# A change to a kernel

A Trainium2 kernel in Tile. Each change is traced through the code before it is run; then its result is given, and at the end why.

## The inputs

From the reference program:

~~~python
D_MODEL = 1024
BATCH = 1
SEQ = 512
DEPTH = 2
GRID_W = 64
CTX_LEN = 256
N_MIXERS = 4
MIX_CONV = 0
MIX_POOL = 1
MIX_MLA = 2
MIX_CHUNK = 3
BRANCH = D_MODEL
EPS = 1e-6
CONV_WIDTH = 31
POOL_WINDOWS = (2, 4, 8, 16)
POOL_GROUP = BRANCH // len(POOL_WINDOWS)
MLA_HEADS = D_MODEL // 128
MLA_NOPE = 128
MLA_ROPE = 64
MLA_V = 128
MLA_Q_RANK = 3 * D_MODEL // 8
MLA_KV_RANK = D_MODEL // 4
MLA_KVC = MLA_KV_RANK + MLA_ROPE
MLA_SCALE = (MLA_NOPE + MLA_ROPE) ** -0.5
ROPE_THETA = 10000.0
Q_BLOCK = 128
CHUNK = 128
CHUNK_GROUPS = 8
CHUNK_GC = BRANCH // CHUNK_GROUPS
DEPTH_2 = 1
SB_HEADS = 16
SB_HEAD_DIM = 64
SB_WIDTH = SB_HEADS * SB_HEAD_DIM
RET_HEADS = 4
RET_QK_DIM = 256
RET_V_DIM = 2 * RET_QK_DIM
RET_QK_WIDTH = RET_HEADS * RET_QK_DIM
RET_V_WIDTH = RET_HEADS * RET_V_DIM
N_BRANCH = 2
BLOCK = 128
D_FF = -(-8 * D_MODEL // (3 * 256)) * 256
ROPE_BASE = 10000.0
N_MOD = 6
IN_WIDTH = 3 * SB_WIDTH + 2 * RET_QK_WIDTH + 2 * RET_V_WIDTH + N_BRANCH * D_MODEL
def setup_inputs(seed=0):
    out = dict(first_inputs(seed))
    for name, value in second_inputs(seed + 1).items():
        if name != "x":
            out[name + "_2"] = value
    return out
def setup_inputs(seed=0):
    import zlib
    import numpy as np
    out = dict(_drawn_inputs(seed))
    spreads = {}
    factors = {'norm_g': 3.2,
     'b_mod': 5.792,
     'cv_db': 8.0,
     'cv_ln_g': 7.122,
     'cv_ln_b': 8.0,
     'pl_scale': 5.311,
     'g_norm1_2': 13.561,
     'b_branch_2': 62.926,
     'g_norm2_2': 13.07,
     'g_final_2': 8.145}
    for name, (base, spread) in spreads.items():
        noise = np.random.default_rng([zlib.crc32(name.encode()), seed]).standard_normal(out[name].shape)
        drawn = base * np.exp(spread * noise) if base else spread * noise
        out[name] = jnp.asarray(drawn.astype(out[name].dtype))
    for name, factor in factors.items():
        out[name] = (out[name] * factor).astype(out[name].dtype)
    return out
~~~

## The kernel

This version passes the check below. Parts that the changes do not touch are left out, as marked.

~~~python
import re
from contextlib import ExitStack
import numpy as np
import concourse.bass as bass
from concourse import mybir
from concourse._compat import with_exitstack
F32 = mybir.dt.float32
F32R = mybir.dt.float32r
AF = mybir.ActivationFunctionType
ALU = mybir.AluOpType
P = 128
T = 512
D = 1024
KC = D // P
DFF = 2816
NF = DFF // P
TAPS = 31
HALO = TAPS // 2
EPS = 1e-6
WINDOWS = (2, 4, 8, 16)
RET_HEADS = 4
BIG = -float(2.0 ** 100)
WIDE = T + 2 * 16
GB = 8
VEC = {}
# ... lines 26 to 33 left out
NVEC, NHEAD = _n, VEC["dw"]
def of(name, pairs):
    return [(name, k, m) for k, m in pairs]
def blocks_m_major(ms, ks):
    return [(k, m) for m in ms for k in ks]
def blocks_k_major(ms, ks):
    return [(k, m) for k in ks for m in ms]
HAND = {getattr(mybir.EngineType, e) for e in ("Activation", "Pool", "DVE", "PE")}
ON_DVE, ON_POOL, ON_PE = (0, 2), (1,), (3, 4, 5, 6, 7)
PLAN = (
    "v g p g l12 e g e p e l4 e p e v g bGG x12 v p e v e bAG v e v bGG e v2 g p2 g c3G p e g e g l13 bVG bVG p l5 "
    "e p bVG p v e bVG v2 x13 e p l6 bVG e l14 e bGV p bGG v e bGG v bGG p g v e p e c4V e bGG x14 l7 v bVV e g p "
    "bGG e bGG g p l15 v e2 v p g bAG x15 bGV g e l16 bVG v p2 e bAG p g p2 bGG p e v bGG e c5V l17 v2 p g x16 bVA "
    "e v x17 e bAG e v2 e bAG v bGG v bVG l18 p2 v e2 bGV e v x18 p e bAG c6V v bVG e p v2 p bGV p l19 bAG e2 c0V e "
    "g c7V x19 c2G l20 c1V l21 s x20 s g l22 x22 s g x21 z0V z1G g l23 y0GAV x23 z2G z3G y1GAV m y3GAV z5G y2GVV "
    "z7G z6G y5GAG m z4V g m y4GVV g m y7GAV m g y6VVG g m m g"
).split()
WAIT = {"v": 1, "q": 1, "k": 1, "min": 2, "max": 1, "split": 2, "exp": 3, "out": 0}
START = "FFSFFFSFFF"
STEP = "WOSFFF"
ON = {"sp": "VVV", "aa": "AVA"}
K8 = range(KC)
CV_FIRST = [0, 8, 1, 9, 2, 10, 3, 11]
CV_REST = [int(t[1:]) for t in PLAN if t[0] == "l"]
TAIL = blocks_k_major(range(6), K8) + blocks_m_major((6, 7), K8)
GRP = [(k, 2 * g + m) for g in range(4) for m in range(2) for k in (2 * g, 2 * g + 1)]
SBQ, SBK, SBV, RQ, RK, RV, RG, BRS, BRR = 0, 8, 16, 24, 32, 40, 56, 72, 80
def wide(base, n=4):
    return [(k, base + i) for k in K8 for i in range(n)]
SB_ORDER = "q0 k0 q1 k1 v0 q2 k2 q3 k3 v1 q4 k4 q5 k5 v2 q6 k6 q7 k7 v3".split()
def in2(name, i):
    if name == "v":
        return wide(SBV + 2 * i, 2)
    if name in "qk":
        return blocks_m_major(((SBQ if name == "q" else SBK) + i,), K8)
    if name == "rqk":
        return blocks_m_major((RQ + 2 * i, RQ + 2 * i + 1, RK + 2 * i, RK + 2 * i + 1), K8)
    if name == "rv":
        return wide(RV + 4 * i)
    if name == "rg":
        return blocks_m_major(range(RG + 4 * i, RG + 4 * i + 4), K8)
    return blocks_m_major(range(BRS, BRS + 16), K8)
BLOCKS = of("cv_w_in", blocks_k_major(CV_FIRST, K8) + blocks_m_major(CV_REST, K8)) + of("cv_w_out", TAIL)
BLOCKS += of("pl_w_in", blocks_m_major(range(16), K8)) + of("pl_w_grp", GRP) + of("pl_w_out", TAIL)
for _w in SB_ORDER:
    BLOCKS += of("w_in_2", in2(_w[0], int(_w[1:])))
for _h in range(RET_HEADS):
    if _h == 0:
        BLOCKS += of("w_in_2", in2("rqk", 0) + in2("rg", 0) + in2("rv", 0))
        BLOCKS += of("w_proj_sb_2", blocks_m_major(K8, K8))
    else:
        BLOCKS += of("w_in_2", in2("rv", _h) + in2("rg", _h))
    BLOCKS += of("w_in_2", in2("rqk", _h + 1) if _h + 1 < RET_HEADS else in2("br", 0))
    BLOCKS += of("w_proj_ret_2", blocks_m_major(K8, range(4 * _h, 4 * _h + 4)))
BLOCKS += of("w_out_2", TAIL)
for _i in range(NF):
    BLOCKS += of("w_ffn_in_2", blocks_m_major((_i, NF + _i), K8))
BLOCKS += of("w_ffn_out_2", blocks_m_major(range(8), range(NF)))
LEAD = 2
CROSS = {1: (4, 0, 3, 1, 5, 3, 4), 2: (4, 2, 5, 2, 7, 4, 2), 3: (4, 0, 3, 1, 5, 3, 2)}
@with_exitstack
def body(ctx: ExitStack, tc, ap, out):
    nc = tc.nc
    PS = bass.MemoryType.PSUM
    const = ctx.enter_context(tc.tile_pool(name="const", bufs=1))
    wst = ctx.enter_context(tc.tile_pool(name="wst", bufs=3))
    gst = ctx.enter_context(tc.tile_pool(name="gst", bufs=2))
    wsp = ctx.enter_context(tc.tile_pool(name="wsp", bufs=3))
    hp = ctx.enter_context(tc.tile_pool(name="hp", bufs=16))
    tiny = ctx.enter_context(tc.tile_pool(name="tiny", bufs=4))
    psm = ctx.enter_context(tc.tile_pool(name="psm", bufs=2, space=PS))
    psr = ctx.enter_context(tc.tile_pool(name="psr", bufs=2, space=PS))
    uid = [0]
    def nm(p):
        uid[0] += 1
        return f"{p}{uid[0]}"
    class Phase:
        def __init__(self, name, bufs):
            self.stack, self.name = ExitStack(), name
            self.pool = {}
            for t, n in bufs.items():
                kw = {"space": PS} if t in "zd" else {}
                n = n[0] if isinstance(n, tuple) else n
                self.pool[t] = self.stack.enter_context(tc.tile_pool(name=f"{name}_{t}", bufs=n, reuse_waits="tile", **kw))
        def close(self):
            self.stack.close()
    phase = [Phase("A", {"y": 4, "e": 14, "p": 2, "dg": 6, "v": 2, "c": 10, "a": 20, "z": 2, "d": 2})]
    def at(tag="a", dt=F32, n=T):
        return phase[0].pool[tag].tile([P, n], dt, tag=tag, name=nm(tag))
    def ht():
        return hp.tile([P, T], F32R, tag="h", name=nm("h"))
    def pm():
        return psm.tile([P, T], F32, tag="m", name=nm("m"))
    def pz():
        return at("z")
    def pd():
        return at("d")
    def pr():
        return psr.tile([P, T], F32, tag="r", name=nm("r"))
    def f(x):
        return x.bitcast(F32)
    mm = nc.tensor.matmul
    V, A, G = nc.vector, nc.scalar, nc.gpsimd
    HALF = (slice(0, 64), slice(64, 128))
    vec = const.tile([P, NVEC], F32, name="vec")
    crow = gst.tile([P, D], F32, tag="g", name="crow")[0:1, :]
    ident = const.tile([P, P], F32, name="ident")
    x = []
    with tc.high_priority(offset=20000):
        for k in range(KC):
            t = const.tile([P, T], F32, name=nm("x"))
            nc.sync.dma_start(out=t, in_=ap["xt"][k])
            x.append(t)
            if k == 0:
                nc.sync.dma_start(out=crow, in_=ap["c"])
        nc.sync.dma_start(out=vec[:, 0:NHEAD], in_=ap["vec"][:, 0:NHEAD])
        nc.sync.dma_start(out=ident, in_=ap["cst"][:, 0:P])
    def vc(name, i, n=1):
        return vec[:, VEC[name] + i:VEC[name] + i + n]
    def silu_c(name):
        t = const.tile([P, D], F32, tag="cb", name=nm("cb"))
        nc.sync.dma_start(out=t, in_=ap[name].broadcast_to((P, D)))
        A.activation(out=t, in_=t, func=AF.Silu)
        return t
    cb = []
    cstr = const.tile([P, 4 * P], F32R, name="cstr")
    identr, tri, upper, mask = (cstr[:, i * P:(i + 1) * P] for i in range(4))
    ones1 = const.tile([P, 1], F32, name="ones1")
    V.memset(ones1, 1.0)
    avg = const.tile([P, P], F32, name="avg")
    V.memset(avg, 1.0 / P)
    halfn = const.tile([P, 4], F32, name="halfn")
    V.memset(halfn, -0.5)
    mod = const.tile([P, 96], F32, name="mod")
    b1 = const.tile([P, 32], F32, name="b1")
    def bias_of(j):
        if j < 24:
            return b1[:, j - 8:j - 7] if 8 <= j < 16 else vc("b_mod0", j)
        if j < 48:
            j -= 24
            return b1[:, j:j + 1] if 8 <= j < 16 else vc("b_mod1", j)
        j -= 48
        if 8 <= j < 16:
            return b1[:, j + 8:j + 9]
        if 32 <= j < 40:
            return b1[:, j - 8:j - 7]
        return vc("b_ada", j)
    done, pace = [0], [0]
    def gemv():
        i = done[0]
        if i >= 96:
            return
        done[0] += 1
        if i == 48:
            cb.append(silu_c("c_2"))
        j = MOD_ORDER[i]
        with tc.high_priority(offset=3000):
            t = gst.tile([P, D], F32, tag="g", name=nm("gw"))
            nc.sync.dma_start(out=t, in_=ap["wmod"][j])
        product = V.tensor_tensor_reduce(
            out=t, in0=t, in1=cb[-1], scale=1.0, scalar=bias_of(j),
            op0=ALU.mult, op1=ALU.add, accum_out=mod[:, j:j + 1])
        tc.keep_in_program_order(product)
    def need(n):
        while done[0] < n:
            gemv()
    at_block, loaded, fetched, groups, lead, ahead = [0], [0], [], {}, [LEAD], [0]
    def fetch(n):
        while len(fetched) <= min(n, len(BLOCKS) // GB - 1):
            w = wst.tile([P, GB * P], F32, tag="w", name=nm("w"))
            with tc.high_priority(offset=3000):
                nc.sync.dma_start(out=w, in_=ap["weights"][len(fetched)])
            fetched.append(w)
    def group(g, engs=None):
        for _ in group_steps(g, engs):
            pass
        return groups[g]
    def group_steps(g, engs=None):
        while loaded[0] <= min(max(g, min(g + lead[0], at_block[0] // GB + 2)), len(BLOCKS) // GB - 1):
            n = loaded[0]
            loaded[0] += 1
            for _ in range(pace[0]):
                gemv()
            fetch(n + ahead[0])
            w, fetched[n] = fetched[n], None
            hi = wsp.tile([P, GB * P], F32R, tag="hi", name=nm("whi"))
            lo = wsp.tile([P, GB * P], F32R, tag="lo", name=nm("wlo"))
            A.copy(out=hi, in_=w)
            yield
            es = engs or (V if n else G,)
            for e, i in zip(es, range(0, GB * P, GB * P // len(es))):
                part = slice(i, i + GB * P // len(es))
                e.tensor_tensor(out=lo[:, part], in0=w[:, part], in1=f(hi[:, part]), op=ALU.subtract)
            groups[n] = hi, lo
            del w
    def block(i, n=1):
        g, r = divmod(at_block[0] + i, GB)
        hi, lo = group(g)
        return hi[:, r * P:(r + n) * P], lo[:, r * P:(r + n) * P]
    def mm3(o, l, r, first, last):
        mm(o, l[0], r[0], start=first, stop=False)
        mm(o, l[0], r[1], start=False, stop=False)
        mm(o, l[1], r[0], start=False, stop=last)
    def cols(hl, a, b):
        return hl[0][:, a:b], hl[1][:, a:b]
    turn = [0]
    def acc():
        turn[0] += 1
        return pm() if turn[0] % 2 else pz()
    def lin(src, ms, kn, evac, halves=False, acc=acc):
        if not halves:
            for m in ms:
                o = acc()
                for k in range(kn):
                    mm3(o, block(0), src[k], k == 0, k == kn - 1)
                    at_block[0] += 1
                evac(m, o, 0, T)
            return
        for a in (0, T // 2):
            b = a + T // 2
            for i, m in enumerate(ms):
                o = acc()
                for k in range(kn):
                    mm3(o[:, a:b], block(i * kn + k), cols(src[k], a, b), k == 0, k == kn - 1)
                evac(m, o, a, b)
        at_block[0] += len(ms) * kn
    def lin_k_steps(src, ms, kn, evac, banks=None):
        for k in range(kn):
            hi, lo = src(k) if callable(src) else src[k]
            ws = [block(i) for i in range(len(ms))]
            if k == 0:
                of = banks or (pm, pm, pz, pz, pd, pd, pr, pr)
                os = [of[i]() for i in range(len(ms))]
            if k == kn - 1:
                for o, w in zip(os, ws):
                    mm3(o, w, (hi, lo), False, True)
            else:
                for o, w in zip(os, ws):
                    mm(o, w[0], hi, start=k == 0, stop=False)
                    mm(o, w[1], hi, start=False, stop=False)
                for o, w in zip(os, ws):
                    mm(o, w[0], lo, start=False, stop=False)
            at_block[0] += len(ms)
            yield
        for i, m in enumerate(ms):
            evac(m, os[i], 0, T)
    def lin_k(*args):
        for _ in lin_k_steps(*args):
            pass
    def split(src, scale=None, into=None, tag="a"):
        hi, lo = into or (at(tag, F32R), at(tag, F32R))
        if scale is None:
            A.copy(out=hi, in_=src)
            V.tensor_sub(out=lo, in0=src, in1=f(hi))
        else:
            A.mul(out=hi, in_=src, mul=scale)
            V.scalar_tensor_tensor(out=lo, in0=src, scalar=scale, in1=f(hi), op0=ALU.mult, op1=ALU.subtract)
        return hi, lo
    def split_in(t, a=0, b=T, into=None, eng=None, n=T, tag="a"):
        hi, lo = into or (at(tag, F32R, n), at(tag, F32R, n))
        V.tensor_copy(out=hi[:, a:b], in_=t[:, a:b])
        (eng or V).tensor_tensor(out=lo[:, a:b], in0=t[:, a:b], in1=f(hi[:, a:b]), op=ALU.subtract)
        return hi, lo
    class Stat:
        def __init__(self, eng):
            self.n, self.acc, self.eng = 0, None, eng
        def add(self, t):
            self.n += 1
            if self.n == 1:
                self.acc = t
                return
            n = self.acc
            self.eng.tensor_tensor(out=n, in0=self.acc, in1=t, op=ALU.add)
    def colsum(ps, c0, tiles, a, b, first=True, last=True):
        for i, t in enumerate(tiles):
            for j in range(a // P, b // P):
                start = first and i == 0 and j == a // P
                mm(ps[:, c0 + j:c0 + j + 1], t[:, j * P:(j + 1) * P], ones1, start=start, stop=last and i == len(tiles) - 1, skip_group_check=True)
    def bcast(ps, r, a, b):
        for j in range(a // P, b // P):
            mm(ps[:, j * P:(j + 1) * P], r[:, j:j + 1].to_broadcast([P, P]), ident, start=True, stop=True)
    def rsqrt_steps(c, sq, n, a, b, rb, begun=False):
        j0, j1 = a // P, b // P
        colsum(c, 0, sq, a, b, not begun)
        yield
        v = tiny.tile([P, 4], F32, tag="v", name=nm("v"))
        V.tensor_scalar(out=v[:, j0:j1], in0=c[:, j0:j1], scalar1=1.0 / n, scalar2=EPS, op0=ALU.mult, op1=ALU.add)
        r = tiny.tile([P, 4], F32, tag="r", name=nm("r"))
        G.tensor_tensor(out=r[:, j0:j1], in0=v[:, j0:j1], in1=halfn[:, j0:j1], op=ALU.pow)
        yield
        bcast(rb, r, a, b)
    class Norm:
        def __init__(self, gcol, shcol, tag, eng=G, n=6):
            self.g, self.sh, self.tag = gcol, shcol, tag
            self.sum, self.n = Stat(eng), n
            self.late, self.tail = [], {}
            self.h = {}
        def chunk(self, m, a, b):
            if m < self.n:
                t = at(self.tag)
                A.activation(out=t, in_=x[m], func=AF.Square)
                if m >= 3 and self.n == 6:
                    self.late.append(t)
                else:
                    self.sum.add(t)
                return
            if m not in self.tail:
                self.tail[m] = at(self.tag)
            A.activation(out=self.tail[m][:, a:b], in_=x[m][:, a:b], func=AF.Square)
        def sum_half(self, m, a, b):
            V.tensor_tensor(out=self.sum.acc[:, a:b], in0=self.sum.acc[:, a:b], in1=self.tail[m][:, a:b], op=ALU.add)
        def sum_late(self):
            for t in self.late[1:] + [self.sum.acc]:
                V.tensor_tensor(out=self.late[0], in0=self.late[0], in1=t, op=ALU.add)
            self.sum.acc = self.late[0]
        def steps(self, a, b, early=False):
            if a == 0:
                self.sums, self.rb = pr(), pr()
            if early:
                colsum(self.sums, 0, [self.sum.acc], a, b, last=False)
                yield
            yield from rsqrt_steps(self.sums, [self.sum.acc] * (not early) + [self.tail[KC - 1]], D, a, b, self.rb, early)
        def stat(self, a, b):
            for _ in self.steps(a, b):
                pass
        def make_steps(self, k, a, b, pool=False):
# ... lines 360 to 363 left out
            V.scalar_tensor_tensor(out=t, in0=x[k][:, a:b], scalar=self.g(k), in1=self.rb[:, a:b], op0=ALU.mult, op1=ALU.mult)
            A.activation(out=hi[:, a:b], in_=t, func=AF.Identity, bias=self.sh(k))
            if pool:
                A.activation(out=t, in_=t, func=AF.Identity, bias=self.sh(k))
            yield
            if pool:
# ... lines 370 to 372 left out
        def make(self, *args):
            for _ in self.make_steps(*args):
                pass
        def makes(self, a, b):
            last = iter(())
            for k in range(KC):
                work = self.make_steps(k, a, b, k % 2)
                next(work)
                next(last, 0)
                last = work
                yield
            next(last, 0)
            yield
    geff = const.tile([P, 32], F32, name="geff")
    def make_geff(i, gname, sccol, k0=0, n=8):
        V.tensor_tensor(out=geff[:, 8 * i + k0:8 * i + k0 + n], in0=vc(gname, k0, n), in1=mod[:, sccol + k0:sccol + k0 + n], op=ALU.mult)
    NE = 64 * len(ON_PE)
    dwr, dwl = at("a", F32R, NE), at("a", F32, NE)
    dws = f(dwr), dwl
    diag = const.tile([P, P // 2], F32, name="diag")
    def taps():
        A.copy(out=dwr, in_=vc("dwe", 0, NE))
        V.tensor_sub(out=dwl, in0=vc("dwe", 0, NE), in1=f(dwr))
        V.tensor_tensor(out=diag, in0=ident[:, 0:P // 2], in1=ident[:, P // 2:P], op=ALU.add)
# ... lines 397 to 426 left out
    WY = T + 2 * HALO
    H2 = T // 2
    WE = H2 + 16
# ... lines 430 to 433 left out
    def tap(i, j):
        c = VEC["dw"] + i * TAPS + j
        return vec[:, c:c + 1]
    def conv_vector(chunks):
        ys = [ytile.pop(i) for i in chunks]
        for i in chunks:
            cv[i] = at("d")
        for j in range(TAPS):
            for y, i in zip(ys, chunks):
                if j == 0:
                    V.tensor_scalar(out=cv[i], in0=y[:, 0:T], scalar1=tap(i, 0), scalar2=vc("db", i), op0=ALU.mult, op1=ALU.add)
                else:
                    V.scalar_tensor_tensor(out=cv[i], in0=y[:, j:j + T], scalar=tap(i, j), in1=cv[i], op0=ALU.mult, op1=ALU.add)
            yield
    def conv_pool(i):
        y, o = ytile.pop(i), at("v")
        A.activation(out=o, in_=y[:, 0:T], func=AF.Identity, scale=tap(i, 0), bias=vc("db", i))
        for j in range(1, TAPS):
            p = at("p")
            A.mul(out=p, in_=y[:, j:j + T], mul=tap(i, j))
            G.tensor_tensor(out=o, in0=o, in1=p, op=ALU.add)
            if j == TAPS - 1:
                cv[i] = o
            yield
    def conv_tensor(i):
        ys, o = ytile.pop(i), pz()
        for g in range(2):
            for n in range(4):
                dg = early.pop(0)
                for j in range(4):
                    q = 15 - 4 * n - j
                    r = ys[g][0][:, q:q + H2], ys[g][1][:, q:q + H2]
                    mm3(o[:, g * H2:(g + 1) * H2], cols(dg, j * P, j * P + P), r, q == 15 and g == 0, q == 0 and g == 1)
                if g == 1 and n == 3:
                    cv[i] = o
                yield
    def conv_end(i, eng):
        v = cv.pop(i)
        if not shift:
            c = v
            if i not in ON_POOL:
                c = at("c")
                A.copy(out=c, in_=v)
            m = pr()
            mm(m, avg, c, start=True, stop=True)
            s = at("a")
# ... lines 480 to 492 left out
        q = at("v" if to_sum else "c")
        A.activation(out=q, in_=t, func=AF.Square)
        if not to_sum:
            to_sum.extend((t, q))
# ... lines 497 to 503 left out
    def ev_in(m, o, a, b):
# ... lines 505 to 507 left out
        if m < 16:
            i = m - 8
            s = at()
            A.activation(out=s, in_=o, func=AF.Sigmoid)
            v = pending.pop(i)
            if i in ON_PE:
# ... lines 514 to 528 left out
        t = at()
        A.activation(out=t, in_=o, func=AF.Silu)
        pending[m] = t
    def chain(make, chunks):
        for i in chunks:
            yield from make(i)
    def layer_stats():
        st = pr()
        colsum(st, 0, to_sum[:1], 0, T)
        colsum(st, 4, to_sum[1:], 0, T)
        yield
        mean = tiny.tile([P, 4], F32, tag="v", name=nm("mean"))
        V.tensor_scalar(out=mean, in0=st[:, 0:4], scalar1=1.0 / D, scalar2=None, op0=ALU.mult)
        msq = tiny.tile([P, 4], F32, tag="v2", name=nm("msq"))
        V.tensor_tensor(out=msq, in0=mean, in1=mean, op=ALU.mult)
        var = tiny.tile([P, 4], F32, tag="v3", name=nm("var"))
        V.scalar_tensor_tensor(out=var, in0=st[:, 4:8], scalar=1.0 / D, in1=msq, op0=ALU.mult, op1=ALU.subtract)
        V.tensor_scalar(out=var, in0=var, scalar1=EPS, scalar2=None, op0=ALU.add)
        rl = tiny.tile([P, 4], F32, tag="r", name=nm("rl"))
        G.tensor_tensor(out=rl, in0=var, in1=halfn, op=ALU.pow)
        mr = tiny.tile([P, 4], F32, tag="r2", name=nm("mr"))
        V.scalar_tensor_tensor(out=mr, in0=mean, scalar=-1.0, in1=rl, op0=ALU.mult, op1=ALU.mult)
        yield
        ln.extend((pr(), pr()))
        bcast(ln[0], rl, 0, T)
        bcast(ln[1], mr, 0, T)
        ln.append(at("c"))
        A.copy(out=ln[2], in_=ln[0])
# ... lines 557 to 559 left out
    def z_norm(k, eng):
        rb, mb, rs = ln
        t = yc[k]
        eng.tensor_tensor(out=t, in0=t, in1=rb if eng is V else rs, op=ALU.mult)
        V.tensor_tensor(out=t, in0=t, in1=mb, op=ALU.add)
        A.activation(out=t, in_=t, func=AF.Silu, scale=vc("ln_g", k), bias=vc("ln_b", k))
    def z_gate(k, eng, eng_hi, eng_lo):
        t = yc.pop(k)
        eng.tensor_tensor(out=t, in0=t, in1=pending.pop(16 + k), op=ALU.mult)
        hi, lo = zs[k] = at("a", F32R), at("a", F32R)
        if eng_hi is A:
            A.copy(out=hi, in_=t)
        else:
            V.tensor_copy(out=hi, in_=t)
        eng_lo.tensor_tensor(out=lo, in0=t, in1=f(hi), op=ALU.subtract)
    def residual(gate, norm):
        def ev(m, o, a, b):
            V.scalar_tensor_tensor(out=x[m][:, a:b], in0=o[:, a:b], scalar=gate(m), in1=x[m][:, a:b], op0=ALU.mult, op1=ALU.add)
            norm.chunk(m, a, b)
        return ev
    def crossing(which, src, ev, norm, half, free, *tiles):
        (a0, b0), (a1, b1) = LEFT, RIGHT = (0, T // 2), (T // 2, T)
        left, right = norm.steps(*LEFT), norm.steps(*RIGHT)
        makes = norm.makes(*LEFT), norm.makes(*RIGHT)
        def part(i, o, src, a, b, ks=range(KC)):
            for k in ks:
                mm3(o[:, a:b], block(i * KC + k), cols(src[k], a, b), k == 0, k == KC - 1)
        sum_left, cast_left, first_makes, sum_right, cast_right, *lags = CROSS[which]
        lead[0], g = 0, at_block[0] // GB
        o = half()
        part(0, o, src, *LEFT)
        ev(6, o, *LEFT)
        o = half()
        part(1, o, src, *LEFT)
        norm.sum_late()
        ev(7, o, *LEFT)
        norm.sum_half(6, *LEFT)
        o = free()
        part(0, o, src, *RIGHT, range(sum_left))
        next(left)
        next(left)
        group(g + 2)
        part(0, o, src, *RIGHT, range(sum_left, KC))
        ev(6, o, *RIGHT)
        norm.sum_half(6, *RIGHT)
        at_block[0] += KC
        weights = group_steps(g + 3, (V, G))
        next(weights)
        o = free()
        part(0, o, src, *RIGHT, range(cast_left))
        next(left, 0)
        part(0, o, src, *RIGHT, range(cast_left, KC))
        at_block[0] += KC
        for k in range(first_makes):
            next(makes[0])
            if k == 1:
                next(weights, 0)
        ev(7, o, *RIGHT)
        res = [of() for of in tiles]
        n = len(res)
        def his(a, b, i, k):
            o, w, t = res[i][:, a:b], block(i * KC + k), norm.h[k][0][:, a:b]
            mm(o, w[0], t, start=k == 0, stop=False)
            mm(o, w[1], t, start=False, stop=False)
        def los(a, b, i, k):
            mm(res[i][:, a:b], block(i * KC + k)[0], norm.h[k][1][:, a:b], start=False, stop=k == KC - 1)
        for half, lag in zip((LEFT, RIGHT), lags):
            for step in range(KC + lag * n):
                if half is LEFT:
                    next(makes[0], 0)
                for i in range(n):
                    k = step - lag * i
                    if 0 <= k < KC:
                        his(*half, i, k)
                    if 0 <= k - lag < KC:
                        los(*half, i, k - lag)
                if half is LEFT and step == sum_right:
                    next(right)
                    next(right)
                if half is LEFT and step == cast_right:
                    next(right, 0)
                    group(g + 4, (V, G))
                    for _ in makes[1]:
                        pass
        at_block[0] += n * KC
        lead[0] = LEAD
        turn[0] = 1
        return res
    running = {"p": chain(conv_pool, ON_POOL), "e": chain(conv_tensor, ON_PE), "v": conv_vector(ON_DVE)}
    with tc.manual_schedule(engines=HAND):
        n0 = Norm(lambda k: geff[:, k:k + 1], lambda k: mod[:, k:k + 1], "c")
        A.preload_act_table_set("silu_and_others")
        cb.append(const.tile([P, D], F32, tag="cb", name=nm("cb")))
        os = [at("z"), at("d")]
        for i, o in enumerate(os):
            mm(o, ones1[0:1, :].to_broadcast([1, P]), crow[:, i * T:(i + 1) * T], start=True, stop=True)
        sq = Stat(V)
        for k in range(KC):
            t = at("c")
            A.activation(out=t, in_=x[k], func=AF.Square)
            sq.add(t)
            if k in (5, 6):
                A.activation(out=cb[0][:, (k - 5) * T:(k - 4) * T], in_=os[k - 5], func=AF.Silu)
        n0.rb = pr()
        def first():
            for i, (name, c) in enumerate((("b_mod0", 8), ("b_mod1", 8), ("b_ada", 8), ("b_ada", 32))):
                V.tensor_scalar(out=b1[:, 8 * i:8 * i + 8], in0=vc(name, c, 8), scalar1=1.0, scalar2=None, op0=ALU.add)
            need(1)
            yield
            need(2)
            make_geff(0, "norm_g0", 8, 0, 1)
            block(0)
            with tc.high_priority(offset=3000):
                nc.sync.dma_start(out=vec[:, NHEAD:], in_=ap["vec"][:, NHEAD:])
            yield
        lead[0] = 0
        work = first()
        for _ in rsqrt_steps(pr(), [sq.acc], D, 0, T, n0.rb):
            next(work)
        lead[0] = 1
        lin_k(h0, CV_FIRST, KC, ev_in)
        lead[0], ahead[0] = LEAD, 1
        engine = {"V": V, "A": A, "G": G}
        raw, zs = {}, [None] * KC
        n1 = Norm(lambda k: geff[:, 8 + k:9 + k], lambda k: mod[:, 24 + k:25 + k], "c")
        ev_out = residual(lambda m: mod[:, 16 + m:17 + m], n1)
        products = lin_k_steps(lambda k: zs[k], range(6), KC, ev_out)
        for act in PLAN:
            kind, n, on = re.fullmatch(r"([a-z])(\d*)([A-Z]*)", act).groups()
            n = int(n or 1)
            if kind == "l":
                lin(n0.h, (n,), KC, lambda m, o, a, b: raw.update({m: o}), acc=pm)
            if kind == "x" or kind == "l" and n < 8:
                ev_in(n, raw.pop(n), 0, T)
            elif kind in running:
                for _ in range(n):
                    next(running[kind], 0)
            elif kind == "b":
                for _ in range(n):
                    early.append(diagonals(*later.pop(0), [engine[e] for e in on]))
            elif kind == "g":
                need(done[0] + n)
            elif kind == "c":
                conv_end(n, engine[on])
            elif kind == "s":
                next(stats)
            elif kind == "z":
                z_norm(n, engine[on])
            elif kind == "y":
                z_gate(n, *[engine[e] for e in on])
            elif kind == "m":
                next(products)
        need(40)
        make_geff(1, "norm_g1", 32)
        for _ in products:
            pass
        first = crossing(1, zs, ev_out, n1, pr, pz, pm, pm, pz)
    cst = at()
    nc.sync.dma_start(out=cst, in_=ap["cst"])
    V.tensor_copy(out=cstr, in_=cst)
    cnt = []
    for i in range(4):
        t = at("v" if i < 2 else "p")
        nc.scalar.dma_start(out=t, in_=ap["cnt"][i])
        cnt.append(t)
    pooled, sg = {}, {}
    def pool_chunk(m, v):
        w = WINDOWS[m // 2]
        W = T + 16
        cur, n = v, 1
        while n < w:
            s = at("y", F32, W)
            G.tensor_tensor(out=s[:, 0:W - 2 * n + 1], in0=cur[:, 0:W - 2 * n + 1], in1=cur[:, n:W - n + 1], op=ALU.add)
            cur, n = s, 2 * n
        t = at("c")
        G.tensor_tensor(out=t, in0=cur[:, 8 - w // 2:8 - w // 2 + T], in1=cnt[m // 2], op=ALU.mult)
        V.tensor_sub(out=t, in0=t, in1=v[:, 8:8 + T])
        pooled[m] = split_in(t)
    vt = {}
    def ev_pl(m, o, a, b):
        if m < 8:
            if m not in vt:
                vt[m] = at("y", F32, T + 16)
                V.memset(vt[m][:, 0:8], 0.0)
                V.memset(vt[m][:, 8 + T:16 + T], 0.0)
            A.copy(out=vt[m][:, 8 + a:8 + b], in_=o[:, a:b])
            if b == T:
                pool_chunk(m, vt.pop(m))
        else:
            t = at("dg" if m < 12 else "a")
            A.activation(out=t, in_=o, func=AF.Silu)
            sg[m - 8] = t
    for m, o in enumerate(first):
        ev_pl(m, o, 0, T)
    for m in range(len(first), 16):
        lin(n1.h, (m,), KC, ev_pl)
        need(done[0] + (2 if m < 6 else 1))
    z1 = [None] * KC
    def ev_g(m, o, a, b):
        t = at("c")
        V.scalar_tensor_tensor(out=t, in0=o, scalar=vc("pl_scale", m), in1=sg.pop(m), op0=ALU.mult, op1=ALU.mult)
        hi, lo = z1[m] = at("a", F32R), at("a", F32R)
        A.copy(out=hi, in_=t)
        (G if m % 2 else V).tensor_tensor(out=lo, in0=t, in1=f(hi), op=ALU.subtract)
    for g in range(4):
        lin([pooled[2 * g], pooled[2 * g + 1]], (2 * g, 2 * g + 1), 2, ev_g)
    n2 = Norm(lambda k: geff[:, 16 + k:17 + k], lambda k: mod[:, 48 + k:49 + k], "c")
    ev = residual(lambda m: mod[:, 40 + m:41 + m], n2)
    with tc.manual_schedule(engines=HAND):
        tc.keep_in_program_order(A.preload_act_table_set("natural_log_exp_and_others"))
        for k, _ in enumerate(lin_k_steps(z1, range(6), KC, ev)):
            need(min(64, done[0] + 2))
            if k == KC - 1:
                need(64)
                make_geff(2, "g1", 56)
        first = crossing(2, z1, ev, n2, pr, pm, pz, pz)
    phase[0].close()
    phase[0] = Phase("B", {"o": 8, "s": 14, "u": (8, T // 2), "g": 6, "a": 20, "z": 4})
    h = n2.h
    BANKS = ([(0, 0, T)], [(1, 0, T - P), (3, T - P, P)], [(2, 0, 2 * P)])
    WHERE = {j: (n, off, w) for n, bank in enumerate(BANKS) for j, off, w in bank}
    q_, k_, v_, osb = {}, {}, {}, []
    def lin_in(m):
        o = pm()
        for k in range(KC):
            mm3(o, block(0), h[k], k == 0, k == KC - 1)
            at_block[0] += 1
            if k == KC // 2 - 1:
                yield
        return o
# ... lines 790 to 810 left out
    def run(task):
        for wait in task[1]:
            if wait:
                task[0] = wait
                return
        tasks.remove(task)
    def post(work):
        tasks.append([0, work])
        run(tasks[-1])
        return work
    def tick():
        for t in list(tasks):
            t[0] -= 1
            if t[0] <= 0:
                run(t)
    def finish(work):
        for t in list(tasks):
            while t[1] is work and t in tasks:
                run(t)
    def split_steps(o, t):
        A.copy(out=t[:, :, 0, :], in_=o)
        yield WAIT["v"]
        V.tensor_sub(out=t[:, :, 1, :], in0=o, in1=f(t[:, :, 0, :]))
    def sb_q(i, o):
        q_[i] = [at("a", F32R) for _ in HALF]
        for t, a in zip(q_[i], HALF):
            A.mul(out=t[a], in_=o[a], mul=0.125)
        yield WAIT["q"]
        for t, a, b in zip(q_[i], HALF, HALF[::-1]):
            V.scalar_tensor_tensor(out=t[b], in0=o[a], scalar=0.125, in1=f(t[a]), op0=ALU.mult, op1=ALU.subtract)
    def sb_k(i, o):
        res, lo = [at("a", F32R) for _ in HALF], at("a", F32R)
        k_[i] = res, lo
        for t, a in zip(res, HALF):
            A.copy(out=t[a], in_=o[a])
        yield WAIT["k"]
        for t, a in zip(res, HALF):
            V.tensor_sub(out=lo[a], in0=o[a], in1=f(t[a]))
        for t, a, b in zip(res, HALF, HALF[::-1]):
            V.tensor_copy(out=t[b], in_=f(t[a]))
    def sb_tile(n, dt=F32):
        return at("u", dt, T // 2) if n == 2 else at("s", dt)
    def sb_split(t, n, w, on):
        hi, lo = sb_tile(n, F32R), sb_tile(n, F32R)
        if on[n] == "A":
            A.copy(out=hi[:, 0:w], in_=t[:, 0:w])
        else:
            V.tensor_copy(out=hi[:, 0:w], in_=t[:, 0:w])
        G.tensor_tensor(out=lo[:, 0:w], in0=t[:, 0:w], in1=f(hi[:, 0:w]), op=ALU.subtract)
        return hi, lo
    def sb_scores(hd):
# ... lines 862 to 866 left out
        for n in (1, 2, 0):
            bank = BANKS[n]
            z = pz() if n < 2 else pr()
            w = bank[-1][1] + bank[-1][2]
            for bi, (j, off, wj) in enumerate(bank):
# ... lines 872 to 880 left out
        def softplus():
            ts = {n: sb_tile(n) for n in zs}
            yield WAIT["min"]
            for n, (z, w) in zs.items():
                V.tensor_scalar(out=ts[n][:, 0:w], in0=z[:, 0:w], scalar1=40.0, scalar2=None, op0=ALU.min)
                A.activation(out=ts[n][:, 0:w], in_=ts[n][:, 0:w], func=AF.Exp)
                A.activation(out=ts[n][:, 0:w], in_=ts[n][:, 0:w], func=AF.Ln, bias=1.0)
            yield WAIT["max"]
            for n, (z, w) in zs.items():
# ... lines 890 to 900 left out
    def sb_weights(zs, sp, work):
# ... lines 902 to 909 left out
        def exps():
            es = {n: sb_tile(n) for n in zs}
            for n, (z, w) in zs.items():
                A.activation(out=es[n][:, 0:w], in_=z[:, 0:w], func=AF.Exp)
            yield WAIT["exp"]
            for n, (z, w) in zs.items():
                aa[n] = sb_split(es[n], n, w, ON["aa"])
# ... lines 917 to 926 left out
        def total():
            if hd % 2 == 0:
                osb.append(at("o"))
            t = osb[i][r, :]
            A.copy(out=t, in_=o[HALF[1 - hd % 2], :])
            yield WAIT["out"]
            V.tensor_tensor(out=t, in0=o[r, :], in1=t, op=ALU.add)
        post(total())
    rot = []
    def ret_qk(hd):
        if not rot:
            for i in range(2):
                rot.append(at("g"))
                nc.scalar.dma_start(out=rot[i], in_=ap["rot"][i])
        res = []
        for base in (RQ, RK):
# ... lines 943 to 954 left out
    def fill_all():
        for w, o in zip(SB_ORDER, first):
            finish(post((sb_q if w[0] == "q" else sb_k)(int(w[1:]), o)))
        for w in SB_ORDER[len(first):]:
            yield from sb_lin(w)
        yield from ret_qk(0)
        for e in range(4):
            o = yield from lin_in(RG + e)
            gate0.append(at("g"))
            V.tensor_copy(out=gate0[-1], in_=o)
            yield
    gate0 = []
    fill = fill_all()
    def go(n):
        for _ in range(n):
            next(fill, 0)
            tick()
# ... lines 972 to 1000 left out
    def ret_gate(hd):
        sg = []
        def ev(m, o, a, b):
            t = at("s")
            A.activation(out=t, in_=o, func=AF.Silu)
            sg.append(t)
        lin(h, range(RG + 4 * hd, RG + 4 * hd + 4), KC, ev)
        return sg
    def lin_tok():
        os = [pz() if j < 2 else pm() for j in range(4)]
        for k in range(KC):
            wh, wl = block(0, 4)
            at_block[0] += 4
            for j, o in enumerate(os):
                hh, hl = cols(h[k], j * P, j * P + P)
                mm(o, hh, wh, start=k == 0, stop=False)
                mm(o, hh, wl, start=False, stop=False)
                mm(o, hl, wh, start=False, stop=k == KC - 1)
        return [split(o) for o in os]
    def ret_scores(hd, q, k_):
        dec = at("s")
        nc.scalar.dma_start(out=dec, in_=ap["dec"][hd])
        sc = {}
        for bank, of in zip(BANKS, (pr, pr, pz)):
            z = of()
            n = bank[-1][1] + bank[-1][2]
# ... lines 1027 to 1040 left out
    def ret_out(sc, v, sg, meanwhile):
        sq = Stat(G)
        oo = []
        for e in range(4):
# ... lines 1045 to 1052 left out
            q2 = at("s")
            A.activation(out=q2, in_=o, func=AF.Square)
            sq.add(q2)
        rb = pr()
        next(meanwhile)
        for i, _ in enumerate(rsqrt_steps(pr(), [sq.acc], 512, 0, T, rb)):
            if i == 1:
                next(meanwhile)
# ... lines 1061 to 1070 left out
    def ev_sb(m, o, a, b):
        psb[m] = at()
        A.copy(out=psb[m], in_=o)
    def ev_ret(m, o, a, b):
        if m not in pret:
            pret[m] = at("o")
            A.copy(out=pret[m], in_=o)
        else:
            V.tensor_tensor(out=pret[m], in0=o, in1=pret[m], op=ALU.add)
    gret, merged = {}, [None] * KC
    def ev_br(m, o, a, b):
        t = at("s")
        A.activation(out=t, in_=o, func=AF.Sigmoid, bias=vc("b_br", m - BRS))
        if m < BRR:
            G.tensor_tensor(out=psb[m - BRS], in0=t, in1=psb[m - BRS], op=ALU.mult)
        else:
            m -= BRR
            G.tensor_tensor(out=pret[m], in0=pret[m], in1=t, op=ALU.mult)
            G.tensor_tensor(out=pret[m], in0=pret[m], in1=psb.pop(m), op=ALU.add)
            gret[m] = t
    def ev_last(m, o, a, b):
        t = gret.pop(m)
        V.tensor_tensor(out=t, in0=o, in1=t, op=ALU.mult)
        V.tensor_tensor(out=t, in0=t, in1=pret.pop(m), op=ALU.add)
        hi, lo = at("a", F32R), at("a", F32R)
        A.copy(out=hi, in_=t)
        (G if m % 2 else V).tensor_tensor(out=lo, in0=t, in1=f(hi), op=ALU.subtract)
        merged[m] = hi, lo
    def ret_branches():
        for m in range(BRS, BRS + 16):
            lin(h, (m,), KC, ev_br)
            yield
    def pairwise(steps):
        for i, _ in enumerate(steps):
            if i % 2:
                yield
    psb, pret = {}, {}
    for hd in range(RET_HEADS):
        q, k_ = ret_in.pop(hd)
        if hd == 0:
            osb = [split_in(osb[i], into=(at("o" if i else "s", F32R), at("s", F32R))) for i in range(KC)]
        v = lin_tok()
        sc = ret_scores(hd, q, k_)
        if hd == 0:
            lin(osb, range(8), KC, ev_sb)
            sg = gate0
            for t in sg:
                tc.keep_in_program_order(A.activation(out=t, in_=t, func=AF.Silu))
        else:
            sg = ret_gate(hd)
        res = ret_out(sc, v, sg, pairwise(ret_qk(hd + 1)) if hd < RET_HEADS - 1 else ret_branches())
        del sc, v, sg
        if hd < RET_HEADS - 1:
            lin(res, range(8), 4, ev_ret)
        else:
            lin(res, range(8), 4, ev_last)
    pace[0] = 0
    n3 = Norm(lambda k: geff[:, 24 + k:25 + k], lambda k: mod[:, 72 + k:73 + k], "s")
    ev = residual(lambda m: mod[:, 64 + m:65 + m], n3)
    with tc.manual_schedule(engines=HAND):
        for k, _ in enumerate(lin_k_steps(merged, range(6), KC, ev, (pr, pr, pz, pz, pz, pz))):
            need(min(88, done[0] + 2))
            if k == KC - 1:
                need(88)
                make_geff(3, "g2", 80)
        first = crossing(3, merged, ev, n3, pm, pz, pm, pm)
    phase[0].close()
    phase[0] = Phase("C", {"c": 8, "a": 44, "z": 4})
    h = n3.h
    u2 = [None] * NF
    sil = {}
    def ev_f(m, o, a, b):
        if m < NF:
            if m not in sil:
                sil[m] = at("c")
            A.activation(out=sil[m][:, a:b], in_=o[:, a:b], func=AF.Silu)
            return
        i = m - NF
        t = sil[i]
        V.tensor_tensor(out=t[:, a:b], in0=o[:, a:b], in1=t[:, a:b], op=ALU.mult)
        u2[i] = split_in(t, a, b, u2[i])
    for m, o in zip((0, NF), first):
        ev_f(m, o, 0, T)
    for i in range(1, NF):
        lin(h, (i, NF + i), KC, ev_f)
        need(min(96, done[0] + 1))
    fin = Norm(None, None, "c", n=7)
    ev = residual(lambda m: mod[:, 88 + m:89 + m], fin)
    lin(u2, range(7), NF, ev)
    ON_G = (1, 3, 5)
    def result(a, b):
        rs = at("c")
        A.copy(out=rs[:, a:b], in_=fin.rb[:, a:b])
        for n, ks in enumerate(((0,), (1, 2), (3, 4), (5, 6), (7,))):
            ts = f(ht()).rearrange("p (k t) -> p k t", k=2)[:, 0:len(ks), :]
            for i, k in enumerate(ks):
                if k in ON_G:
                    G.tensor_tensor(out=ts[:, i, :], in0=scaled[k][:, a:b], in1=rs[:, a:b], op=ALU.mult)
                else:
                    V.scalar_tensor_tensor(out=ts[:, i, :], in0=x[k][:, a:b], scalar=vc("gf", k), in1=fin.rb[:, a:b], op0=ALU.mult, op1=ALU.mult)
            (nc.scalar if n % 2 and a else nc.sync).dma_start(out=out[ks[0]:ks[-1] + 1, :, a:b].rearrange("k p t -> p k t"), in_=ts)
    with tc.manual_schedule(engines=HAND):
        scaled = {}
        for k in ON_G:
            scaled[k] = at("c")
            A.mul(out=scaled[k], in_=x[k], mul=vc("gf", k))
        steps = iter(())
        for a in (0, T // 2):
            b = a + T // 2
            o = acc()
            for k in range(NF):
                mm3(o[:, a:b], block(k), cols(u2[k], a, b), k == 0, k == NF - 1)
                if k in (4, 5, 10):
                    next(steps, 0)
                if k == 10 and a:
                    result(0, a)
                if k == 16:
                    steps = fin.steps(a, b, True)
                    next(steps)
            ev(7, o, a, b)
        for _ in steps:
            pass
        result(a, b)
    phase[0].close()
MOD_ORDER = []
for _i in range(8):
    MOD_ORDER += [_i, 8 + _i]
MOD_ORDER += list(range(16, 96))
def columns(v):
    return np.ascontiguousarray(np.asarray(v, np.float32).reshape(-1, P).T)
def tables():
    i = np.arange(P)
    ident = np.eye(P)
    tri = -(i[:, None] >= i[None, :]).astype(np.float64)
    upper = -(i[:, None] < i[None, :]).astype(np.float64)
    mask = np.where(i[:, None] >= i[None, :], BIG, 0.0)
    cst = np.concatenate([ident, tri, upper, mask], 1).astype(np.float32)
    t = np.arange(T)
    cnt = np.stack([1.0 / (np.minimum(t + w // 2, T) - np.maximum(t - w // 2, 0)) for w in WINDOWS])
    cnt = np.ascontiguousarray(np.broadcast_to(cnt[:, None], (4, P, T))).astype(np.float32)
    gamma = 1.0 - 2.0 ** (-5.0 - np.arange(RET_HEADS))
    diff = t[None, :] - i[:, None]
    dec = np.stack([np.where(diff >= 0, g ** np.maximum(diff, 0), 0.0) / 16.0 for g in gamma]).astype(np.float32)
    inv = (np.float32(10000.0) ** (-np.arange(0, 256, 2, dtype=np.float32) / np.float32(256))).astype(np.float32)
    ang = (inv[:, None] * t[None, :].astype(np.float32)).astype(np.float64)
    rot = np.stack([np.cos(ang), np.sin(ang)]).astype(np.float32)
    return {"cst": cst, "cnt": cnt, "dec": dec, "rot": rot}
def taps_by_half(dw, db):
    w = np.zeros((2, P // 2, len(ON_PE), 2, 32), np.float32)
    for n, i in enumerate(ON_PE):
        t = np.ascontiguousarray(dw[:, i * P:(i + 1) * P].T).reshape(2, P // 2, TAPS).transpose(1, 0, 2)[:, :, ::-1]
        w[0, :, n, :, 1:32] = t
        w[1, :, n, :, 0:31] = t
    b = np.stack([db.reshape(8, 2, P // 2)[i] for i in ON_PE]).reshape(2 * len(ON_PE), P // 2).T
    return w.reshape(P, -1), np.concatenate([b, b], 0)
def arrays_of(i):
    i = {k: np.asarray(v) for k, v in i.items()}
    a = {}
    a["xt"] = np.ascontiguousarray(i["x"][0].T).reshape(KC, P, T)
    a["c"], a["c_2"] = i["c"].reshape(1, D), i["c_2"].reshape(1, D)
    wm = np.concatenate([i["w_mod"][0].T, i["w_mod"][1].T, i["w_ada_2"][0].T], 0).reshape(96, P, D)
    a["wmod"] = np.ascontiguousarray(wm)
    dw = i["cv_dw"][0]
    a["vec"] = np.concatenate([
        columns(i["norm_g"][0]), columns(i["norm_g"][1]), columns(i["b_mod"][0]), columns(i["b_mod"][1]), columns(i["b_ada_2"][0]),
        np.ascontiguousarray(dw.T.reshape(8, P, TAPS).transpose(1, 0, 2)).reshape(P, 8 * TAPS),
        columns(i["cv_db"][0]), *taps_by_half(dw, i["cv_db"][0]), columns(i["cv_ln_g"][0]), columns(i["cv_ln_b"][0]), columns(i["pl_scale"][0]),
        columns(i["g_norm1_2"][0]), columns(i["g_norm2_2"][0]), columns(i["g_final_2"]),
        columns(i["b_branch_2"][0]),
    ], 1)
    w = {n: i[n][0].reshape(i[n].shape[1] // P, P, -1, P) for n in dict.fromkeys(b[0] for b in BLOCKS) if n != "pl_w_grp"}
    g = i["pl_w_grp"][0].reshape(4, 2, P, 2, P)
    b = np.stack([g[m // 2, k % 2, :, m % 2, :] if n == "pl_w_grp" else w[n][k, :, m, :] for n, k, m in BLOCKS])
    a["weights"] = np.ascontiguousarray(b.reshape(-1, GB, P, P).transpose(0, 2, 1, 3)).reshape(-1, P, GB * P)
    a.update(tables())
    return a
def kernel(**inputs):
    import concourse.bacc as bacc
    import concourse.tile as tile
    from concourse.bass_utils import run_bass_kernel_spmd
    nc = bacc.Bacc("TRN2", target_bir_lowering=False, num_devices=1)
    arrays = arrays_of(inputs)
    ap = {n: nc.dram_tensor(f"in_{n}", a.shape, mybir.dt.from_np(a.dtype), kind="ExternalInput").ap() for n, a in arrays.items()}
    out = nc.dram_tensor("out_x", (KC, P, T), F32, kind="ExternalOutput").ap()
    with tile.TileContext(nc) as tc:
        body(tc, ap, out)
    r = run_bass_kernel_spmd(nc, [{f"in_{n}": a for n, a in arrays.items()}], core_ids=[0])
    got = np.asarray(r.results[0]["out_x"])
    return np.ascontiguousarray(got.reshape(D, T).T).reshape(1, T, D)
~~~

## The check

Each version is built for the chip and then run in the instruction-level simulator with its race detector on. The run must end, and the outputs must be finite and agree with the reference within bounds. A version can fail by a data race, a semaphore race, a deadlock, NaN or inf, wrong values, a read of memory that it has not written, or a refusal by the build. The simulator fills memory that was never written with NaN and refuses most reads of bytes that still belong to an earlier tile. Tile gives a tile its slot at its first write; tiles of one tag take their slots in the order in which the code first writes them, while other ready work may be reordered; a deadlock over slots is found when the kernel is built. The race detector takes semaphore waits and drains, with what follows from them, as order. Queue order serves between TensorE's matmuls and transposes, except in the row-tile case below; on another engine it does not order a compute instruction's write after an earlier compute instruction's read, whatever the distance. It also counts as data races, when nothing orders them, two engines on one PSUM bank and 32-partition quadrant, reads included; two matmuls from different row tiles of one tiling mode into one bank and quadrant; and two Pool instructions in which different Q7 cores both read or both write the same 16 partitions, the cores being counted from each operand's start partition. A wait on an engine's compute instruction covers its earlier compute instructions. Most reads of SBUF or PSUM bytes last written under another tensor's name are refused, padding included.

## Change 1, to the kernel above

~~~diff
--- before.py
+++ after.py
@@ -138,6 +138,7 @@
     vec = const.tile([P, NVEC], F32, name="vec")
     crow = gst.tile([P, D], F32, tag="g", name="crow")[0:1, :]
     ident = const.tile([P, P], F32, name="ident")
+    ccol = const.tile([P, KC], F32, name="ccol")
     x = []
     with tc.high_priority(offset=20000):
         for k in range(KC):
@@ -148,6 +149,7 @@
                 nc.sync.dma_start(out=crow, in_=ap["c"])
         nc.sync.dma_start(out=vec[:, 0:NHEAD], in_=ap["vec"][:, 0:NHEAD])
         nc.sync.dma_start(out=ident, in_=ap["cst"][:, 0:P])
+        nc.sync.dma_start(out=ccol, in_=ap["ccol"])
     def vc(name, i, n=1):
         return vec[:, VEC[name] + i:VEC[name] + i + n]
     def silu_c(name):
@@ -190,6 +192,12 @@
         with tc.high_priority(offset=3000):
             t = gst.tile([P, D], F32, tag="g", name=nm("gw"))
             nc.sync.dma_start(out=t, in_=ap["wmod"][j])
+        if j in MOD_ON_PE:
+            o = pr()
+            for k in range(KC):
+                mm(o[:, 0:1], t[:, k * P:(k + 1) * P], ccol[:, k:k + 1], start=k == 0, stop=k == KC - 1)
+            A.activation(out=mod[:, j:j + 1], in_=o[:, 0:1], func=AF.Identity, bias=bias_of(j))
+            return
         product = V.tensor_tensor_reduce(
             out=t, in0=t, in1=cb[-1], scale=1.0, scalar=bias_of(j),
             op0=ALU.mult, op1=ALU.add, accum_out=mod[:, j:j + 1])
@@ -679,6 +687,7 @@
         lead[0] = 1
         lin_k(h0, CV_FIRST, KC, ev_in)
         lead[0], ahead[0] = LEAD, 1
+        A.activation(out=ccol, in_=ccol, func=AF.Silu)
         engine = {"V": V, "A": A, "G": G}
         raw, zs = {}, [None] * KC
         n1 = Norm(lambda k: geff[:, 8 + k:9 + k], lambda k: mod[:, 24 + k:25 + k], "c")
@@ -1196,6 +1205,7 @@
 for _i in range(8):
     MOD_ORDER += [_i, 8 + _i]
 MOD_ORDER += list(range(16, 96))
+MOD_ON_PE = set(range(16, 40))
 def columns(v):
     return np.ascontiguousarray(np.asarray(v, np.float32).reshape(-1, P).T)
 def tables():
@@ -1229,6 +1239,9 @@
     a["xt"] = np.ascontiguousarray(i["x"][0].T).reshape(KC, P, T)
     a["c"], a["c_2"] = i["c"].reshape(1, D), i["c_2"].reshape(1, D)
     wm = np.concatenate([i["w_mod"][0].T, i["w_mod"][1].T, i["w_ada_2"][0].T], 0).reshape(96, P, D)
+    a["ccol"] = np.ascontiguousarray(a["c"].reshape(KC, P).T)
+    for j in MOD_ON_PE:
+        wm[j] = wm[j].reshape(P, KC, P).transpose(2, 1, 0).reshape(P, D)
     a["wmod"] = np.ascontiguousarray(wm)
     dw = i["cv_dw"][0]
     a["vec"] = np.concatenate([
~~~

### Trace

**Step 1. The hunks.**
- Hunk 1: new `ccol = const.tile([P, KC], F32)`, 32 bytes a partition, pool `const`.
- Hunk 2: a DMA fills `ccol` from `ap["ccol"]`.
- Hunk 3: `gemv()` gains a branch for `j in MOD_ON_PE`. It takes `o = pr()` (pool `psr`, tag `r`, two slots), issues eight matmuls into `o[:, 0:1]`, and a ScalarE activation writes `mod[:, j:j+1]`.
- Hunk 4: `A.activation(out=ccol, in_=ccol, func=AF.Silu)` after `lin_k(h0, ...)`.
- Hunk 5: `MOD_ON_PE = set(range(16, 40))`.
- Hunk 6: the host adds `a["ccol"]` and rearranges `wm[j]` for those rows.

**Step 2. Is the host layout right?** Before the change, `wm[j][p, d]` is the weight from input d to output `j*128+p`. `reshape(P, KC, P)` gives [p, k, q] with d = 128k+q. `transpose(2, 1, 0)` gives [q, k, p], and the last reshape gives `t[q, 128k+p]`. The matmul takes `t[:, k*P:(k+1)*P]` as stationary [q, p] and `ccol[:, k:k+1]` as moving. `a["c"].reshape(KC, P).T` is [q, k] = c[128k+q]. The sum over q and k is the full dot product of 1024 terms. `np.concatenate` returns a new writable array, and the transposed right side cannot merge k with p as a view, so it is copied before it is assigned. The values agree with the old dot product; this closes.

**Step 3. Who writes `ccol` before it is read, and with which c?** The DMA fills all eight columns, then Silu works in place on the same tile. `MOD_ORDER` holds 0..15 shuffled in its first 16 places and then j = i. How many gemvs happen before the Silu? `first()` calls `need(2)`; the body of `h0` is left out. The count can be checked from the other end: `PLAN` holds 7 `g` tokens in its first string, 2 in the second, 5 in the third, 0 in the fourth, 4 in the fifth and 5 in the sixth, which is 23. `need(40)` follows, so 16 done before the plan fits, with one trip left to `need(40)`. Then the j = 16..39 calls are those of the plan and of `need(40)`, all after the Silu. `cb.append(silu_c("c_2"))` comes only at i = 48, so c is the right vector. This closes as far as the printed lines go.

**Step 4. Operand legality.** The matmul is fp32 by fp32 with K = 128, M = 128, N = 1, output in one PSUM bank. ScalarE reads PSUM and writes SBUF with a [P, 1] bias. `bias_of(j)` for 16..39 gives `vc("b_mod0", j)` for j < 24, `vc("b_mod1", j-24)` for 24..31 and `b1[:, 8:16]` for 32..39. `b1` is written in `first()`. The group starts with `start=k == 0` in its own bank, so it clears no other group's bits. Nothing is illegal here.

**Step 5. Do the two `psr` slots suffice for early trips?** The first `g` has i = 16. It takes a slot, PE writes it and ACT reads it, after which it is free. `conv_end` takes `m = pr()` when `shift` is empty; its readers are partly left out. The first fifteen `g` tokens lie before the first `s`. At `g` 16, after the second `s`, `st` has been read by the `mean` and `var` instructions, already emitted. No printed line shows a shortage up to that trip.

**Step 6. What does the third `s` hold?** The fifth string reads `l21 s x20 s g l22 x22 s g x21 z0V z1G g l23 y0GAV x23 z2G ...`. The third `next(stats)` runs `ln.extend((pr(), pr()))`, then `bcast(ln[0], rl, 0, T)` and `bcast(ln[1], mr, 0, T)`. Both tiles are first written here, so both slots of tag `r` are taken. Readers: `z_norm` has `V.tensor_tensor(out=t, in0=t, in1=mb, op=ALU.add)` for every chunk, and `rb` when the engine is V. The z order is 0, 1, 2, 3, 5, 7, 6, 4. The last reader of both is `z4V`, in the sixth string. Neither slot is free before VectorE has run `z4V`.

**Step 7. The `g` right after the third `s`.** It is the 17th: i = 32, j = 32, inside 16..39. The branch runs `o = pr()`, a third live tile on two slots. Its first write, the matmul with k = 0, must wait for `ln[0]` or `ln[1]` to be released, so for `z4V`. Could PE merely stall while VectorE gets there? The code stands in `tc.manual_schedule(engines=HAND)` with PE, Activation, DVE and Pool, so each engine keeps the written order.
- PE: the j = 32 matmuls wait for `z4V`.
- ACT: `A.activation(out=mod[:, j:j + 1], in_=o[:, 0:1], ...)` waits for those matmuls. Behind it in ACT order is the Silu of `z0V`.
- Pool: `y0GAV` multiplies `t` by `pending`, and waits for that Silu.
- ACT: `A.copy(out=hi, in_=t)` of `y0` waits for the Pool product.
- DVE: `eng_lo` of `y0GAV` is V, so the subtraction `lo = t - hi` waits for that copy. In DVE order it precedes the `z4V` instructions.

So `z4V` waits for `y0`'s subtraction, that for ACT, ACT for the matmul, and the matmul for `z4V`. The cycle is closed.

**Step 8. Can anything break the cycle?** The second slot does not help: `ln[1]` is read by the `mb` add of `z4V`, and `ln[0]` by its `rb` multiply. `ln[2]` is an SBUF copy that serves only the G cases. The old branch used no PSUM tile, and so never met this. Left-out lines 557 to 559 come after both `bcast` calls and cannot withdraw the printed reads in `z_norm`. The deadlock stands on every order the manual schedule allows.

**Step 9. Remaining places.** The `g` after `z1G` (j = 33) would meet the same full pool. Later `g` tokens follow `z4V`, so they would find slots. In `crossing`, `need(40)` has already run, so no PE gemv falls among its `pr` tiles. The 32-byte `ccol` is small growth.

**Step 10. Weighing.** Layout, bias, operands and the Silu order hold. One fault is certain: a third `psr` tile is demanded while `ln` holds both slots, with its consumer on ACT ahead of the work that would release them. The slot cycle should be found when the kernel is built, before any value is computed. The forecast is a deadlock.

Verdict before the run: it deadlocks (chance of passing: 4 in 100).

### Result

The version deadlocked.

~~~text
DeadlockException: Deadlock detected!
Tile cb612_3476 (needed by I-3477, InstDMACopy from kernel.py::157) is waiting for a slot of tag 'cb' of pool 'const' (bufs=1); all of that tag's slots are held by cb11_146.
Tile gw423_2486 (needed by I-2487, InstDMACopy from kernel.py::194) is waiting for a slot of tag 'g' of pool 'gst' (bufs=2); all of that tag's slots are held by gw394_2330, gw397_2350.
Tile w425_2498 (needed by I-2499, InstDMACopy from kernel.py::213) is waiting for a slot of tag 'w' of pool 'wst' (bufs=3); all of that tag's slots are held by w387_2286, w400_2363, w408_2411.
Tile r395_2332 (needed by I-2333, InstMatmult from kernel.py::198) is waiting for a slot of tag 'r' of pool 'psr' (bufs=2); all of that tag's slots are held by r391_2318, r392_2319.
If the tiles on a line above must be live at the same time, raise bufs= for their tag or give some of them another tag.
  line 1268, in kernel: with tile.TileContext(nc) as tc:
~~~

## Trying a fix

Step 7 found it: r395, wanted at line 198, is the j = 32 tile; r391 and r392 are `ln[0]` and `ln[1]`. gw394 feeds r395; gw397 is step 9's j = 33 trip, equally stuck. Both trips need slots before the third `s`, so their tokens move there.

~~~diff
--- before.py
+++ after.py
@@ -46,5 +46,5 @@
     "bGG e bGG g p l15 v e2 v p g bAG x15 bGV g e l16 bVG v p2 e bAG p g p2 bGG p e v bGG e c5V l17 v2 p g x16 bVA "
     "e v x17 e bAG e v2 e bAG v bGG v bVG l18 p2 v e2 bGV e v x18 p e bAG c6V v bVG e p v2 p bGV p l19 bAG e2 c0V e "
-    "g c7V x19 c2G l20 c1V l21 s x20 s g l22 x22 s g x21 z0V z1G g l23 y0GAV x23 z2G z3G y1GAV m y3GAV z5G y2GVV "
+    "g c7V x19 c2G l20 c1V l21 s x20 s g l22 g x22 g s x21 z0V z1G l23 y0GAV x23 z2G z3G y1GAV m y3GAV z5G y2GVV "
     "z7G z6G y5GAG m z4V g m y4GVV g m y7GAV m g y6VVG g m m g"
 ).split()
~~~

The count of 23 tokens stays. Trips 32 and 33 now wait only for reads already issued, and the third `s` waits for their ScalarE reads, also issued earlier. The remaining five tokens follow `z4V`, the last printed reader of `ln`. `psr` keeps two slots and no space is added. The remaining risk is a value or race fault that the build's deadlock hid, or a left-out reader; passing looks likely. Chance of passing: 85 in 100.

The patched version passed the check.

The run confirms that all 23 tokens, still on PE, find slots and give agreeing values; the patched version was not run on a chip. The cycle is cured with no part of the change undone; only the late placing of two trips is given up. "wait only for reads already issued" is too narrow: both also wait for their own weight loads. "Both trips need slots before the third `s`" is too strong: after `z4V` would do as far as the slots go, though that placing was not run.

## Why change 1 failed

A tile of a full tag waits for the last use of a tile that holds a slot. Under `tc.manual_schedule(engines=HAND)` each listed engine keeps the written order, so the last use of at least one holder must not stand, through data or any engine's order, behind the new tile's work. Before the change a `gemv()` was one VectorE product with its output in SBUF; it took no slot of tag `r`, so that tag did not limit where a `g` could stand.

On a chip. The build stops while the instructions are being ordered, so no program exists and nothing reaches a chip.

The trace in hindsight. Steps 6 and 7 decided it, and both hold. Step 7's j = 32 rests on 16 trips done before the plan; step 3 inferred that from `need(40)`, since the body of `h0` is not printed. Step 5 rested partly on the unseen part of `conv_end`; it calls the readers of `m` partly left out, but no printed line reads that tile.

The patched version bears out steps 2 to 4 in the simulator: the host layout, the in-place Silu of `ccol`, and the bias for j = 16 to 39, with the `b1` columns for 32 to 39. Step 9's claim that the `g` tokens after `z4V` find slots was run too, and holds.

To carry over. When work is moved to an engine that needs a tile of a shared tag with few slots inside a hand-ordered schedule, list at each call the tiles that already hold that tag's slots, and check that the last use of at least one of them does not wait, through data or any engine's written order, for the new work.
